# A change to a kernel

A Trainium2 kernel in Tile. Each change is traced through the code before it is run; then its result is given, and at the end why.

## The inputs

From the reference program:

~~~python
D_MODEL = 1024
BATCH = 1
SEQ = 512
DEPTH = 2
GRID_W = 64
CTX_LEN = 256
N_EVEN = (DEPTH + 1) // 2
N_ODD = DEPTH // 2
NA_HEADS = 8
HEAD_DIM = D_MODEL // (2 * NA_HEADS)
NA_WIDTH = NA_HEADS * HEAD_DIM
NA_WIN_H = 8
NA_WIN_W = 16
SC_WIDTH = D_MODEL - NA_WIDTH
SC_CONV = 3
HY_WIDTH = D_MODEL // 2
HY_ORDER = 2
HY_SHORT = 3
HY_BANDS = 16
HY_EMB = 1 + 2 * HY_BANDS
HY_FFN = 64
HY_TARGET = 1e-2
HY_FAST = 0.3
HY_SLOW = 1.5
HY_MAX_DECAY = math.log(HY_TARGET) / HY_FAST
HY_MIN_DECAY = math.log(HY_TARGET) / HY_SLOW
CF_WIDTH = D_MODEL - HY_WIDTH
CF_CONV_WIDTH = 31
EVEN_IN = 3 * NA_WIDTH + 3 * SC_WIDTH
ODD_IN = 3 * HY_WIDTH + 2 * CF_WIDTH
N_GROUPS = 4
EXPERTS_PER_GROUP = 4
N_EXPERTS = N_GROUPS * EXPERTS_PER_GROUP
TOP_K = 2
D_EXPERT = D_MODEL // 4
RMS_EPS = 1e-6
LN_EPS = 1e-5
NEG_INF = -1e30
kernel_name = 'hybrid_natten_hyena_conformer_hmoe_dit'
~~~

The reference program's inputs, by name, type and shape:

~~~text
x: float32 [1, 512, 1024]
c: float32 [1, 1024]
ctx: float32 [1, 256, 1024]
c_ctx: float32 [1024]
ada_w: float32 [2, 1024, 6144]
ada_b: float32 [2, 6144]
norm1_g: float32 [2, 1024]
norm2_g: float32 [2, 1024]
w_in_even: float32 [1, 1024, 3072]
qn_g: float32 [1, 64]
kn_g: float32 [1, 64]
na_rpb: float32 [1, 8, 15, 31]
sc_conv_w: float32 [1, 3, 512]
w_in_odd: float32 [1, 1024, 2560]
hy_short_w: float32 [1, 3, 1536]
hy_w1: float32 [1, 33, 64]
hy_b1: float32 [1, 64]
hy_w2: float32 [1, 64, 64]
hy_b2: float32 [1, 64]
hy_w3: float32 [1, 64, 2048]
hy_freq: float32 [1, 2, 64]
hy_bias: float32 [1, 2, 512]
cf_conv_w: float32 [1, 31, 512]
cf_conv_b: float32 [1, 512]
cf_ln_g: float32 [1, 512]
cf_ln_b: float32 [1, 512]
w_out: float32 [2, 1024, 1024]
moe_w_group: float32 [2, 1024, 4]
moe_b_group: float32 [2, 4]
moe_w_router: float32 [2, 1024, 16]
moe_b_router: float32 [2, 16]
moe_w_gate: float32 [2, 16, 1024, 256]
moe_w_up: float32 [2, 16, 1024, 256]
moe_w_down: float32 [2, 16, 256, 1024]
~~~

## The kernel

This version passes the check below. Parts that the changes do not touch are left out, as marked.

~~~python
import math
from contextlib import ExitStack
import numpy as np
import concourse.bass as bass
import concourse.tile as tile
from concourse import mybir
F32 = mybir.dt.float32
F32R = mybir.dt.float32r
F16 = mybir.dt.float16
I32 = mybir.dt.int32
AF = mybir.ActivationFunctionType
ALU = mybir.AluOpType
AX = mybir.AxisListType
PSUM = bass.MemoryType.PSUM
DRAM = bass.MemoryType.DRAM
RMS_EPS = 1e-6
LN_EPS = 1e-5
# ... lines 18 to 24 stand in the diff
NP1, NP2, NQ2, NQ3 = 8, 9, 10, 11
class Build:
    def __init__(self, tc, A, out, dbg=None, stop=99):
        self.tc, self.nc, self.A, self.out = tc, tc.nc, A, out
        self.dbg = dbg or {}
        self.stop = stop
    def D(self, name, ap):
        if name in self.dbg:
            self.nc.sync.dma_start(self.dbg[name], ap)
    def run(self):
        with ExitStack() as st:
            self.setup(st)
            with ExitStack() as s0:
                self.even(s0)
            self.odd_setup(st)
            with ExitStack() as s1:
                self.mid(s1, 0)
            with ExitStack() as s2:
                self.odd(s2)
            with ExitStack() as s3:
                self.mid(s3, 1)
    def pool(self, st, name, bufs=1, **kw):
        return st.enter_context(self.tc.tile_pool(name=name, bufs=bufs, **kw))
    def setup(self, st):
        nc, A = self.nc, self.A
        self.cp = self.pool(st, "cp")
        self.rawp = self.pool(st, "raw", 5)
# ... lines 52 to 54 left out
        self.ps = self.pool(st, "ps", 2, space=PSUM)
# ... lines 56 to 58 left out
        self.xd = self.dp.tile([512, 1024], F32, name="xd")
# ... lines 60 to 76 left out
    def mmt(self):
        return self.ps.tile([128, 512], F32, tag="mm", name="mm", bufs=4)
    def trt(self):
        return self.ps.tile([128, 512], F32, tag="tr", name="tr", bufs=2)
    def sct(self):
        return self.ps.tile([128, 512], F32, tag="sc", name="sc", bufs=2)
    def raw_load(self, src, view=None):
        raw = self.rawp.tile([128, 1024], F32, tag="raw", name="raw")
        dst = raw if view is None else view(raw)
        self.nc.sync.dma_start(dst, src)
        return raw
    def split(self, raw3, lo_engine=None):
        nc = self.nc
        sh = list(raw3.shape)
        hi = self.wp.tile(sh, F32R, tag="whi", name="whi")
        lo = self.wp.tile(sh, F32R, tag="wlo", name="wlo")
        nc.scalar.copy(hi, raw3)
        (lo_engine or nc.vector).tensor_tensor(lo, raw3, hi, op=ALU.subtract)
        return hi, lo
    def chunk(self, w, c0):
        res = []
        v = w.rearrange("(k p) c -> p k c", p=128)
        for u in range(4):
            raw = self.raw_load(v[:, 2 * u:2 * u + 2, c0:c0 + 512],
                                lambda r: r.rearrange("p (k c) -> p k c", k=2))
            res.append(self.split(raw.rearrange("p (k c) -> p k c", k=2)))
        return res
    def mm3(self, ps, lh, ll, rh, rl, first, last):
        nc = self.nc
        nc.tensor.matmul(ps, lh, rh, start=first, stop=False)
        nc.tensor.matmul(ps, lh, rl, start=False, stop=False)
        nc.tensor.matmul(ps, ll, rh, start=False, stop=last)
    def proj_tok(self, uh, ul, W, t, ks=range(8)):
        ps = self.mmt()
        for k in ks:
            wh, wl = W[k // 2]
            sl = slice(t * 128, t * 128 + 128)
            self.mm3(ps, uh[k][:, sl], ul[k][:, sl], wh[:, k % 2, :], wl[:, k % 2, :], k == ks[0], k == ks[-1])
        return ps
    def proj_ch(self, uh, ul, w, c0, lo_engine=None):
        v3 = lambda r: r.rearrange("p (k c) -> p k c", k=8)
        raw = self.raw_load(w.rearrange("(k p) c -> p k c", p=128)[:, :, c0:c0 + 128], v3)
        wh, wl = self.split(v3(raw), lo_engine)
        ps = self.mmt()
        for k in range(8):
            self.mm3(ps, wh[:, k, :], wl[:, k, :], uh[k], ul[k], k == 0, k == 7)
        return ps
    def rstd(self, ss, n, eps, name):
        nc = self.nc
        m = ss.shape[1]
        r = self.wk.tile([128, m], F32, name=name, tag=f"rs{m}", bufs=4)
        nc.vector.tensor_scalar(r, ss, 1.0 / n, eps, op0=ALU.mult, op1=ALU.add)
        r2 = self.wk.tile([128, m], F32, name=name, tag=f"rt{m}", bufs=4)
        self.last_pow = nc.gpsimd.tensor_tensor(r2, r, self.mhalf[:, :m], op=ALU.pow)
        return r2
    def inv_rms(self, x):
        nc = self.nc
        ss = self.wk.tile([128, 2], F32, tag="ss", name="ss", bufs=4)
# ... lines 135 to 140 left out
    def ada(self, l, j):
        nc, A = self.nc, self.A
        bias = self.wk.tile([128, 512], F32, tag="t2", name="adab")
        b = A["ada_b"]
        nc.gpsimd.dma_start(bias, bass.AP(tensor=b.tensor, offset=b.offset + l * 6144 + j * 2048,
                                          ap=[[512, 4], [0, 32], [1, 512]]))
        ps = self.mmt()
# ... lines 148 to 154 left out
        rows = self.ep2.tile([128, 512], F32, tag="adar", name="adar", bufs=1)
        nc.vector.tensor_tensor(rows, ps, bias, op=ALU.add)
# ... lines 157 to 163 left out
    def ada_first(self, q, bufs=None):
        nc, A = self.nc, self.A
        ps = self.trt()
        raws = []
        for s in range(2):
            for kh in range(2):
                src = A["ada_w"][0, kh * 512:kh * 512 + 512, s * 1024 + q * 256:s * 1024 + q * 256 + 256]
                raw = bufs[2 * s + kh] if bufs else self.rawp.tile([128, 1024], F32, tag="raw", name="raw")
                nc.sync.dma_start(raw.rearrange("p (k c) -> p k c", k=4), src.rearrange("(k p) c -> p k c", p=128))
                raws.append(raw)
# ... lines 174 to 179 left out
        nc.scalar.copy(rows[:, 0:256], ps[:, 0:256])
# ... lines 181 to 186 left out
        for s in range(2):
            i = 8 * s + 2 * q
            nc.vector.tensor_tensor(cols[:, i:i + 2, :], pt[:, 4 * s:4 * s + 4].rearrange("p (a b) -> p a b", b=2),
                                    self.adc[:, i:i + 2, None].to_broadcast([128, 2, 2]), op=ALU.add)
        nc.vector.scalar_tensor_tensor(cols[:, i:i + 2, :], cols[:, i:i + 2, :], 1.0,
                                       self.adc[:, 16 + 2 * q:18 + 2 * q, None].to_broadcast([128, 2, 2]),
                                       op0=ALU.add, op1=ALU.mult)
    def gain_rows(self, src, l, p0, rows):
        nc = self.nc
        g = self.wk.tile([128, 512], F32, tag="t2", name="gainr")
        nc.gpsimd.dma_start(g[p0:p0 + 64], bass.AP(tensor=src.tensor, offset=src.offset + l * 1024,
# ... lines 198 to 202 left out
        ps = self.trt()
# ... lines 204 to 208 left out
    def bcast(self, l, i, o):
        src = self.adad[l][i // 2][2 * (i % 2):2 * (i % 2) + 2, :].rearrange("a b -> (a b)")
        self.nc.gpsimd.dma_start(o, src.rearrange("(o n) -> o n", o=1).to_broadcast([128, 1024]))
# ... lines 212 to 222 left out
    def u_T(self, tiles, cols, i, hs, ls, ks, grid=False):
        nc = self.nc
        w = 128 * len(tiles)
        for k in ks:
# ... lines 227 to 233 left out
            nc.scalar.activation(hd, src, AF.Identity, bias=b, scale=a)
# ... lines 235 to 237 left out
            nc.vector.tensor_tensor(ls[k], u[:, :w], hs[k], op=ALU.subtract)
    def head_norm(self, ps, dst):
# ... lines 240 to 243 left out
        nc.vector.tensor_reduce(ss, sq.rearrange("p (h d) -> p h d", d=64), op=ALU.add, axis=AX.X)
        r = self.rstd(ss, 64, RMS_EPS, "rh")
        nc.vector.tensor_tensor(dst.rearrange("p (h d) -> p h d", d=64), ps.rearrange("p (h d) -> p h d", d=64),
                                r[:, :, None].to_broadcast([128, 8, 64]), op=ALU.mult)
    def tick(self, n):
        self.due += n
        while self.due >= 1:
            self.due -= 1
            if next(self.fill, self) is self:
                return
    def even(self, st):
        nc, A = self.nc, self.A
# ... lines 256 to 276 left out
        W = self.chunk(we, 512)
# ... lines 278 to 283 left out
        pk = [self.mmt() for _ in range(4)] + [self.sct() for _ in range(2)]
        pair = []
        for t in range(6):
            h, lo, i = (uh, ul, t) if t < 4 else (ch, cl, t - 4)
            pair.append((h, lo, slice(i * 128, i * 128 + 128)))
        for q in range(4):
# ... lines 290 to 294 left out
            for k in ks:
                for t, (h, lo, sl) in enumerate(pair):
                    self.mm3(pk[t], h[k][:, sl], lo[k][:, sl], W[k // 2][0][:, k % 2, :], W[k // 2][1][:, k % 2, :],
# ... lines 298 to 310 left out
        self.fill, self.due = rest(), 0
        W = self.chunk(we, 1024)
        for t in range(4):
            nc.scalar.copy(vt[:, t, :], self.proj_tok(uh, ul, W, t))
            self.tick(PRE[0])
        nc.gpsimd.dma_start(vs[0:64, :, :], vt[64:128, 0:3, :])
        nc.gpsimd.dma_start(vs[64:128, :, :], vt[0:64, 1:4, :])
        for t in range(2):
            nc.scalar.copy(vt[:, 4 + t, :], self.proj_tok(ch, cl, W, t))
            self.tick(PRE[0])
        W = self.chunk(we, 0)
        for t in range(4):
            self.head_norm(self.proj_tok(uh, ul, W, t), qn[t])
            self.tick(PRE[0])
        def rel_bias(c):
            for i, b in enumerate(bias[2 * (c % 2):2 * (c % 2) + 2]):
                nc.gpsimd.dma_start(b[:, 0:3, :], A["rpb"][2 * c + i])
                b4 = b[:, 0:3, :].rearrange("p a (k r) -> p a k r", r=8)
                nc.gpsimd.tensor_tensor(b4, b4, mask[:, :, :, None].to_broadcast([128, 3, 32, 8]), op=ALU.add)
        def prep(c):
# ... lines 331 to 334 left out
            for n0, tiles in ((0, kn[0:4]), (512, kn[4:6])):
# ... lines 336 to 339 left out
                for i in range(2):
                    r = slice(64 * i, 64 * i + 64)
                    nc.scalar.activation(ks[0:64, i, n0:n0 + w], pt[r, :w], AF.Copy, scale=gq[r, 1:2])
                    nc.vector.scalar_tensor_tensor(ks[64:128, i, n0:n0 + w], pt[r, :w], gq[r, 1:2],
                                                   ks[0:64, i, n0:n0 + w], op0=ALU.mult, op1=ALU.subtract)
# ... lines 345 to 347 left out
            for i in range(2):
                r = slice(64 * i, 64 * i + 64)
                nc.scalar.activation(qs[0:64, i, 0, :], pt[r, :], AF.Copy, scale=gq[r, 0:1])
                nc.vector.scalar_tensor_tensor(qs[0:64, i, 1, :], pt[r, :], gq[r, 0:1], qs[0:64, i, 0, :],
                                               op0=ALU.mult, op1=ALU.subtract)
                nc.gpsimd.tensor_copy(qs[64:128, i, :, :], qs[0:64, i, :, :])
            return qs, ks, bs
        with self.tc.issue_after(self.last_pow.ins):
# ... lines 356 to 358 left out
        for s in range(4):
            gb = ep2.tile([128, 512], F32, tag="gb", name="gb", bufs=1)
            nc.scalar.copy(gb, self.proj_ch(uh, ul, we, 1536 + s * 128))
            self.tick(PRE[1])
            gc = ep2.tile([128, 512], F32, tag="gc", name="gc", bufs=1)
            nc.scalar.copy(gc, self.proj_ch(uh, ul, we, 2048 + s * 128))
            self.tick(PRE[1])
            m = ep2.tile([128, 528], F32, tag="cm", name="cm", bufs=1)
# ... lines 367 to 369 left out
            self.tick(PRE[1])
# ... lines 371 to 377 left out
            nc.scalar.copy(yc[0][:, s, :], o)
            nc.vector.tensor_tensor(yc[1][:, s, :], o, yc[0][:, s, :], op=ALU.subtract)
# ... lines 380 to 383 left out
        def scores(qk, j):
            qs, ks, bs = qk
            pes = []
            for i in range(2):
                s = self.sct()
# ... lines 389 to 394 left out
                pe = ep2.tile([128, 512], F32, tag="pe", name="pe", bufs=4)
                nm = ep2.tile([128, 1], F32, tag="nm", name="nm", bufs=4)
# ... lines 397 to 399 left out
                z = ep2.tile([128, 1], F32, tag="z", name="z", bufs=4)
                nc.scalar.activation(pe, pe, AF.Exp, bias=nm, scale=-1.0, accum_out=z)
                pes.append((pe, z))
            return pes
        def values(c, j, pes, pv):
            pts = []
            for i, (pe, z) in enumerate(pes):
# ... lines 407 to 411 left out
                pT = ep2.tile([128, 4, 128], F32, tag="pT", name="pT", bufs=3)
                if i == 0:
                    nc.scalar.copy(pT.rearrange("p a b -> p (a b)"), tp)
                else:
                    nc.vector.tensor_copy(pT.rearrange("p a b -> p (a b)"), tp)
                pts.append(pT)
            for bl in range(4):
                for i in range(2):
                    h = 2 * c + i
                    v = vblk[j][bl] if bl < 2 else vt[:, 2 + bl, :]
                    nc.tensor.matmul(pv[64 * i:64 * i + 64, j * 128:j * 128 + 128], v[:, h * 64:h * 64 + 64],
# ... lines 423 to 425 left out
        for n in range(16):
            c, j = n // 4, n % 4
            if j == 0:
                pv = self.mmt()
            if j == 1 and c < 3:
                qk2 = prep(c + 1)
            if j == 3 and c < 3:
                qk = qk2
                if c < 2:
                    rel_bias(c + 2)
            nxt = scores(qk, (j + 1) % 4) if n < 15 else None
            self.tick(PRE[2])
            if n == 13:
                for _ in self.fill:
                    pass
                self.W0 = self.chunk(A["w_out"][0], 0)
            values(c, j, pes, pv)
            pes = nxt
            if j == 3:
                nc.scalar.copy(ya[0][:, c, :], pv)
                nc.vector.tensor_tensor(ya[1][:, c, :], pv, ya[0][:, c, :], op=ALU.subtract)
        self.yh = [ya[0][:, s, :] for s in range(4)] + [yc[0][:, s, :] for s in range(4)]
        self.yl = [ya[1][:, s, :] for s in range(4)] + [yc[1][:, s, :] for s in range(4)]
    def fwd_dft(self, D, se, sd, dst, pool):
        nc = self.nc
# ... lines 451 to 468 stand in the diff
        op = self.oc = self.pool(st, "oc")
        self.Dm = op.tile([128, 12, 128], F32, name="D")
        nc.gpsimd.dma_start(self.Dm, A["dft"])
        tcol = op.tile([128, 4], F32, name="tcol")
        nc.gpsimd.dma_start(tcol, A["tcol"])
        self.tcol = tcol
        self.inv = op.tile([128, 2, 4], F32, name="inv")
        self.hsw = op.tile([128, 3, 12], F32, name="hsw")
        nc.gpsimd.dma_start(self.hsw, A["hsw"])
        self.hb = op.tile([128, 2, 4], F32, name="hb")
        nc.gpsimd.dma_start(self.hb, A["hb"])
        self.cf = op.tile([128, 4, 34], F32, name="cf")
        nc.gpsimd.dma_start(self.cf, A["cf"])
        self.onec = op.tile([128, 1], F32, name="onec")
        nc.gpsimd.memset(self.onec, 1.0)
        self.big = op.tile([128, 4, 512], F32, name="big")
        self.ed = op.tile([128, 4, 2, 256], F32, name="ed")
    def filters(self, pool):
        self.fp = pool
        yield from self.filter_hidden()
        self.T = {}
        nc = self.nc
        decay = self.big[:, 0:2, :].rearrange("p a (b c) -> p (a b) c", b=2)
        for h in range(2):
            dl = self.fp.tile([128, 512], F32, tag="f2", bufs=2, name="delta")
            nc.gpsimd.dma_start(dl[:, 0:256], self.A["delta"][0:1, h * 256:h * 256 + 256].to_broadcast([128, 256]))
            for r in range(4):
                nc.scalar.activation(decay[:, r, :], dl[:, 0:256], AF.Exp, scale=self.tcol[:, r:r + 1])
            for o in range(2):
                yield from self.taps(o, h, decay)
    def taps(self, o, h, decay):
        nc, A = self.nc, self.A
# ... lines 501 to 503 left out
        acc = self.fp.tile([128, 512], F32, name="tacc", tag="tacc", bufs=1)
        hv = self.hid.rearrange("p (m r) -> p r m", r=4)
        for r in range(4):
            ps = self.sct()
            nc.tensor.matmul(ps, hv[:, r, :], w3, start=True, stop=True)
            er = ed[:, r].rearrange("p a b -> p (a b)")
            nc.vector.tensor_tensor(ed[:, r], ps.rearrange("p (a b) -> p a b", a=2),
                                    decay[:, r, None, :].to_broadcast([128, 2, 256]), op=ALU.mult)
            if r == 0:
                nc.scalar.activation(acc, er, AF.Abs)
            else:
                ab = self.fp.tile([128, 512], F32, tag="f2", bufs=2, name="ab")
# ... lines 516 to 519 left out
        ps = self.sct()
# ... lines 521 to 525 left out
        for r in range(4):
            e = self.fp.tile([128, 256], F32, tag="e1", name="e1", bufs=2)
            nc.gpsimd.tensor_tensor(e, ed[:, r, 0, :], ed[:, r, 1, :], op=ALU.add)
            nc.gpsimd.tensor_tensor(ed[:, r, 1, :], ed[:, r, 0, :], ed[:, r, 1, :], op=ALU.subtract)
# ... lines 530 to 534 left out
    def filter_hidden(self):
        nc, A = self.nc, self.A
        w = self.fp.tile([64, 512], F32, tag="tacc", name="fw", bufs=1)
# ... lines 538 to 541 left out
        zT = self.fp.tile([33, 512], F32, tag="f2", bufs=2, name="zT")
# ... lines 543 to 545 left out
        for i, w in enumerate((w1, w2)):
            ps = self.sct()
            nc.tensor.matmul(ps[0:64, :], w, h, start=True, stop=True)
            a = self.fp.tile([64, 512], F32, tag="f2", bufs=2, name="arg")
            nc.vector.tensor_scalar(a, ps[0:64, :], fb[:, i:i + 1], fb[:, 2 + i:3 + i], op0=ALU.add, op1=ALU.mult)
            n = self.fp.tile([64, 512], F32, tag="f2", bufs=2, name="turns")
# ... lines 552 to 560 left out
    def short_conv(self, ps, hsw, j, dst):
# ... lines 562 to 565 left out
        nc.scalar.copy(pad[:, 1:513], ps)
        o = self.wk.tile([128, 512], F32, tag="t2", name="sc")
        nc.scalar.activation(o, pad[:, 1:513], AF.Copy, scale=hsw[:, 1, j:j + 1])
        nc.vector.scalar_tensor_tensor(o, pad[:, 0:512], hsw[:, 0, j:j + 1], o, op0=ALU.mult, op1=ALU.add)
        mr = "p (m r) -> p m r"
        nc.vector.scalar_tensor_tensor(dst.rearrange("p (r m) -> p m r", r=4), pad[:, 2:514].rearrange(mr, r=4),
                                       hsw[:, 2, j:j + 1], o.rearrange(mr, r=4), op0=ALU.mult, op1=ALU.add)
    def long_conv(self, D, Di, src, T, A_, yout):
        nc = self.nc
        ur = self.odd2.tile([128, 4, 256], F32, tag="ur", name="ur", bufs=1)
        for j in range(2):
# ... lines 577 to 579 left out
            nc.scalar.copy(ur[:, :, j * 128:j * 128 + 128], pt.rearrange("p (r c) -> p r c", r=4))
# ... lines 581 to 591 left out
        nc.vector.tensor_tensor(tr, tr, t1, op=ALU.subtract)
# ... lines 593 to 595 left out
        nc.gpsimd.tensor_tensor(vz, T[:, :, 0:2, :], T[:, :, 2:4, :], op=ALU.subtract)
        nc.vector.tensor_tensor(T[:, :, 0, :], uw[:, :, 0, :], uw[:, :, 1, :], op=ALU.add)
        nc.vector.tensor_tensor(T[:, :, 2, :], uw[:, :, 0, :], uw[:, :, 1, :], op=ALU.subtract)
        nc.vector.tensor_tensor(T[:, 0, 1, :], vz[:, 0, 0, :], vz[:, 1, 1, :], op=ALU.subtract)
        nc.vector.tensor_tensor(T[:, 1, 1, :], vz[:, 1, 0, :], vz[:, 0, 1, :], op=ALU.add)
        nc.vector.tensor_tensor(T[:, 0, 3, :], vz[:, 0, 0, :], vz[:, 1, 1, :], op=ALU.add)
        nc.vector.tensor_tensor(T[:, 1, 3, :], vz[:, 1, 0, :], vz[:, 0, 1, :], op=ALU.subtract)
        for j in range(2):
            ps = self.sct()
# ... lines 605 to 609 left out
    def conformer(self, s, ca, g, cf):
# ... lines 611 to 617 left out
        a0, a1 = ca, self.odd2.tile([128, 512], F32, tag="cacc", name="cacc", bufs=1)
        nc.vector.tensor_scalar(a0, pad[:, 0:512], cf[:, s, 0:1], cf[:, s, 31:32], op0=ALU.mult, op1=ALU.add)
        nc.gpsimd.tensor_scalar(a1, pad[:, 1:513], cf[:, s, 1:2], None, op0=ALU.mult)
        for t in range(2, 31):
            if t % 3:
                nc.vector.scalar_tensor_tensor(a0, pad[:, t:t + 512], cf[:, s, t:t + 1], a0, op0=ALU.mult, op1=ALU.add)
            else:
                tm = self.odd2.tile([128, 512], F32, tag="cg", name="tapm")
                nc.scalar.activation(tm, pad[:, t:t + 512], AF.Copy, scale=cf[:, s, t:t + 1])
                nc.gpsimd.tensor_tensor(a1, a1, tm, op=ALU.add)
        nc.vector.tensor_tensor(a0, a0, a1, op=ALU.add)
    def odd(self, st):
        nc, A = self.nc, self.A
# ... lines 631 to 644 left out
        def hyena(i, dst, s):
            self.short_conv(P(i * 512 + s * 128), hsw, 4 * i + s, dst[:, s, :])
        def conf(s):
            nc.scalar.copy(ca[:, s, :], P(1536 + s * 128))
            self.conformer(s, ca[:, s, :], P(2048 + s * 128), cf)
        def chain(o, h):
            T, inv = self.T[o, h], self.inv[:, o, 2 * h:2 * h + 2]
            src = [(v if o == 0 else x1)[:, 2 * h + j, :] for j in range(2)]
            A_ = self.odd2.tile([128, 2, 4, 256], F32, tag="Af", name="Af", bufs=1)
            def yout(j, ps):
                ch = 2 * h + j
                t = self.odd2.tile([128, 512], F32, tag="zt", name="zt")
                nc.scalar.activation(t, src[j], AF.Copy, scale=hb[:, o, ch:ch + 1])
# ... lines 658 to 660 left out
                else:
# ... lines 662 to 665 left out
                    nc.scalar.copy(yz[0][:, ch, :], z)
                    nc.vector.tensor_tensor(yz[1][:, ch, :], z, yz[0][:, ch, :], op=ALU.subtract)
            self.long_conv(D, Di, src, T, A_, yout)
        x2 = yz = None
        for w in ORDER.split():
# ... lines 671 to 698 left out
        for s in range(4):
            nc.vector.tensor_tensor(ca[:, s, :], ca[:, s, :], rs, op=ALU.mult)
            y = self.wk.tile([128, 512], F32, tag="t2", name="y")
            nc.scalar.activation(y.rearrange("p (c r) -> p r c", r=8), ca[:, s, :].rearrange("p (r c) -> p r c", r=8),
                                 AF.Silu, bias=cf[:, s, 33:34], scale=cf[:, s, 32:33])
            nc.scalar.copy(yc[0][:, s, :], y)
            nc.vector.tensor_tensor(yc[1][:, s, :], y, yc[0][:, s, :], op=ALU.subtract)
# ... lines 706 to 708 left out
    def mid(self, st, l):
        nc, A = self.nc, self.A
        mp = self.pool(st, f"mid{l}")
        m2 = self.pool(st, f"midb{l}", 2)
        xr = [mp.tile([128, 1024], F32, name=f"xr{t}") for t in range(4)]
        xsrc = A["x_p"] if l == 0 else self.xd
        for t in range(4):
            nc.sync.dma_start(xr[t], xsrc[t * 128:t * 128 + 128, :])
        gb = [self.bp.tile([128, 2, 1024], F32, tag="b8", name="gb") for _ in range(2)]
        g1b, b2b, a2b, g2b = [gb[i // 2][:, i % 2, :] for i in range(4)]
        for i, o in enumerate((g1b, b2b, a2b, g2b)):
            self.bcast(l, 2 + i, o)
        wr = mp.tile([128, 8, 20], F32, name="wr")
        nc.gpsimd.dma_start(wr, A["wr"][l])
        cst = mp.tile([128, 20], F32, name="cst")
        nc.gpsimd.dma_start(cst, A["br"][l:l + 1, :].to_broadcast([128, 20]))
        ab = mp.tile([128, 2, 8], F32, name="ab")
        for i in range(2):
            src = self.adad[l][2 - i][2 * i:2 * i + 2, :]
            nc.gpsimd.dma_start(ab[:, i, :], src.rearrange("a (q p) -> p (a q)", p=128))
        self.route_setup(mp)
        pc = self.trt()
        for k in range(8):
            nc.tensor.matmul(pc[:, 0:20], ab[:, 1, k:k + 1].to_broadcast([128, 128]), wr[:, k, :],
                             start=(k == 0), stop=(k == 7))
        nc.vector.tensor_tensor(cst, cst, pc[:, 0:20], op=ALU.add)
# ... lines 735 to 740 stand in the diff
        xe = [mp.tile([128, 1024], F32, name=f"xe{i}") for i in range(2)]
        for n in range(2):
            W = self.W0 if l == 0 and n == 0 else self.chunk(A["w_out"][l], n * 512)
            sl = slice(n * 512, n * 512 + 512)
            for t in range(4):
                ps = self.proj_tok(self.yh, self.yl, W, t, (4, 5, 6, 7, 0, 1, 2, 3) if l else range(8))
                tmp = self.wk.tile([128, 512], F32, tag="t2", name="tmp")
                nc.vector.tensor_tensor(tmp, ps, g1b[:, sl], op=ALU.mult)
                nc.vector.tensor_tensor(xr[t][:, sl], xr[t][:, sl], tmp, op=ALU.add)
                pt = self.trt()
                for k in range(4):
                    nc.tensor.transpose(pt[:, k * 128:k * 128 + 128],
                                        xr[t][:, (4 * n + k) * 128:(4 * n + k) * 128 + 128], self.ident)
                junk = self.wk.tile([128, 512], F32, tag="t2", name="junk")
                nc.scalar.activation(junk, xr[t][:, sl], AF.Square, accum_out=ss[:, t, n:n + 1])
                xT = self.wk.tile([128, 4, 128], F32, tag="t2", name="xT")
                nc.scalar.copy(xT.rearrange("p a b -> p (a b)"), pt)
                lp = lps[:, (4 * n + t) * 20:(4 * n + t) * 20 + 20]
# ... lines 759 to 772 stand in the diff
        lg = mp.tile([128, 4, 20], F32, name="lg")
        nc.vector.tensor_tensor(lg, lps[:, 80:160].rearrange("p (a b) -> p a b", a=4), lg0, op=ALU.add)
# ... lines 775 to 795 stand in the diff
                nc.vector.tensor_tensor(xr[t], xr[t], y, op=ALU.add)
            if l == 0:
                nc.sync.dma_start(self.xd[t * 128:t * 128 + 128, :], xr[t])
            else:
                o = self.out.rearrange("(r c) d -> c r d", r=8)[16 * t:16 * t + 16]
                nc.sync.dma_start(o, xr[t])
        if l == 0:
            xn = self.unit_rms(xr, xe + [m2.tile([128, 1024], F32, tag="hm", name="xn") for _ in range(2)])
# ... lines 804 to 821 stand in the diff
        sh = [128, 4, 4]
        m = pool.tile([128, 4], F32, name="fm" + nm)
        nc.vector.tensor_reduce(m, v, op=ALU.max, axis=AX.X)
        eq = pool.tile(sh, F32, name="fe" + nm)
        c = pool.tile([128, 4], F32, name="fc" + nm)
        nc.vector.tensor_tensor(eq, v, m[:, :, None].to_broadcast(sh), op=ALU.is_ge)
        nc.vector.tensor_tensor(eq, eq, self.desc4[:, None, :].to_broadcast(sh), op=ALU.mult)
        nc.vector.tensor_reduce(c, eq, op=ALU.max, axis=AX.X)
        nc.vector.tensor_tensor(eq, eq, c[:, :, None].to_broadcast(sh), op=ALU.is_ge)
        return m, eq
    def route_setup(self, pool):
        nc, A = self.nc, self.A
        K = pool.tile([128, 320], F32, name="rk")
# ... lines 835 to 842 stand in the diff
        tt = nc.vector.tensor_tensor
        G, E = lg[:, :, 0:4], lg[:, :, 4:20].rearrange("p t (g e) -> p t g e", g=4)
        s44, s444, s816 = [128, 4, 4], [128, 4, 4, 4], [128, 4, 2, 16]
        gm, og = self.first_max(G, "g", pool)
        me = f(s444, "me")
        tt(me, E, og[:, :, :, None].to_broadcast(s444), op=ALU.mult)
        es = f(s44, "es")
        nc.vector.tensor_reduce(es, me.rearrange("p t g e -> p t e g"), op=ALU.add, axis=AX.X)
        m1, o1 = self.first_max(es, "a", pool)
        es2 = f(s44, "es2")
        nc.vector.scalar_tensor_tensor(es2, o1, -3.0e38, es, op0=ALU.mult, op1=ALU.add)
        m2, o2 = self.first_max(es2, "b", pool)
        O = f(s816, "oh")
        for k, o in ((0, o1), (1, o2)):
            tt(O[:, :, k].rearrange("p t (g e) -> p t g e", g=4), og[:, :, :, None].to_broadcast(s444),
               o[:, :, None, :].to_broadcast(s444), op=ALU.mult)
        M = f([128, 4, 16], "M", F16)
        tt(M, O[:, :, 0], O[:, :, 1], op=ALU.add)
        pp = lps[:, 192:256]
        for t in range(4):
            for u in range(t + 1):
                nc.tensor.matmul(pp[:, 16 * t:16 * t + 16], self.tri[:, int(u < t), :], M[:, u, :],
                                 start=(u == 0), stop=(u == t))
        eg, gs, d, wt = f(s44, "eg"), f([128, 4], "gs"), f([128, 4], "d21"), f([128, 4, 2], "wtk")
        tt(d, m2, m1, op=ALU.subtract)
        tt(eg, G, gm[:, :, None].to_broadcast(s44), op=ALU.subtract)
        nc.scalar.activation(d, d, AF.Exp)
        nc.scalar.activation(eg, eg, AF.Exp)
# ... lines 871 to 910 stand in the diff
        for lim in (255.5, 383.5):
            nc.vector.scalar_tensor_tensor(dst, src, lim, dst, op0=ALU.is_gt, op1=ALU.add)
# ... lines 913 to 940 stand in the diff
        for h in range(2):
            pt = self.trt()
            for k in range(4):
                nc.tensor.transpose(pt[:, k * 128:k * 128 + 128], xe[:, (4 * h + k) * 128:(4 * h + k) * 128 + 128], self.ident)
# ... lines 945 to 950 stand in the diff
        dsrc = one(A["moe_w_down"][l]).rearrange("(k p) c -> p k c", p=128)
        ps = self.mmt()
        for u in range(4):
# ... lines 954 to 960 stand in the diff
        a = m2.tile([128, 256], F32, tag="act", name="act")
        nc.scalar.activation(a, ps[:, 0:256], AF.Silu)
        nc.vector.tensor_tensor(a, a, ps[:, 256:512], op=ALU.mult)
        pt = self.trt()
        for k in range(2):
            nc.tensor.transpose(pt[:, k * 128:k * 128 + 128], a[:, k * 128:k * 128 + 128], self.ident)
        at = m2.tile([128, 2, 2, 128], F32R, tag="at", name="at")
        hi = at[:, 0].rearrange("p a b -> p (a b)")
        nc.scalar.copy(hi, pt[:, 0:256])
        nc.vector.tensor_tensor(at[:, 1].rearrange("p a b -> p (a b)"), pt[:, 0:256], hi, op=ALU.subtract)
        dw = []
        for k in range(2):
            raw = self.raw_load(dsrc[:, k, :])
            dw.append(self.split(raw))
        o = m2.tile([128, 1024], F32, tag="hm", name="eo")
        for n in range(2):
            ps = self.mmt()
            sl = slice(n * 512, n * 512 + 512)
            for k in range(2):
                self.mm3(ps, at[:, 0, k, :], at[:, 1, k, :], dw[k][0][:, sl], dw[k][1][:, sl], k == 0, k == 1)
            nc.vector.scalar_tensor_tensor(o[:, sl], ps, wt, g2b[:, sl], op0=ALU.mult, op1=ALU.mult)
        return nc.gpsimd.indirect_dma_start(out=self.yd[l][:, :], out_offset=bass.IndirectOffsetOnAxis(ap=di, axis=0),
                                            in_=o, in_offset=None, bounds_check=1023, oob_is_err=False)
def lay(i):
# ... lines 985 to 989 left out
    d["ccol"] = c(np.stack([g["c"].reshape(8, 128).T, g["c_ctx"].reshape(8, 128).T], axis=1))
# ... lines 991 to 993 left out
    d["adc"] = c(np.concatenate([g["ada_b"][0, :2048].reshape(16, 128), g["norm1_g"][0].reshape(8, 128)], axis=0).T)
    d["norm2_g"] = g["norm2_g"]
    d["w_in_even"] = g["w_in_even"][0]
    d["qkg"] = c(np.stack([np.tile(g["qn_g"][0], 2), np.tile(g["kn_g"][0], 2)], axis=1))
    qr = np.arange(8)
    pat = []
    for base, w0 in ((0, 0), (16, 8), (48, 32)):
        dc = np.clip((w0 + np.arange(32))[None, :] - (base + np.arange(16))[:, None], -15, 15) + 15
        dr = np.arange(8)[None, :] - qr[:, None] + 7
        b = g["na_rpb"][0][:, dr[None, :, None, :], dc[:, None, :, None]]
        pat.append(b.reshape(8, 128, 256))
    d["rpb"] = c(np.stack(pat, axis=2))
    d["scw"] = c(g["sc_conv_w"][0].reshape(3, 4, 128).transpose(2, 0, 1))
    d["w_out"] = g["w_out"]
    d["w_in_odd"] = g["w_in_odd"][0]
    fb = np.stack([g["hy_b1"][0], g["hy_b2"][0], g["hy_freq"][0, 0], g["hy_freq"][0, 1]], axis=1)
    d["fb"] = c(fb)
    d["hy_w1"] = g["hy_w1"][0]
    d["hy_w2"] = g["hy_w2"][0]
    d["hy_w3"] = c(g["hy_w3"][0].reshape(64, 2, 2, 512))
    d["hsw"] = c(g["hy_short_w"][0].reshape(3, 12, 128).transpose(2, 0, 1))
    d["hb"] = c(g["hy_bias"][0].reshape(2, 4, 128).transpose(2, 0, 1))
    cf = np.concatenate([g["cf_conv_w"][0], g["cf_conv_b"], g["cf_ln_g"], g["cf_ln_b"]], axis=0)
    d["cf"] = c(cf.reshape(34, 4, 128).transpose(2, 1, 0))
    wr = np.concatenate([g["moe_w_group"], g["moe_w_router"]], axis=2)
    d["wr"] = c(wr.reshape(2, 8, 128, 20).transpose(0, 2, 1, 3))
    d["br"] = c(np.concatenate([g["moe_b_group"], g["moe_b_router"]], axis=1))
    for n in ("moe_w_gate", "moe_w_up", "moe_w_down"):
        d[n] = g[n]
    return d
def consts():
# ... lines 1025 to 1035 stand in the diff
    w = (f32(2.0 * math.pi) * np.arange(512, dtype=f32) / f32(512)).astype(f32)
    bands = np.linspace(1e-4, 15, 16, dtype=f32)
    bw = (bands[:, None] * w[None, :]).astype(f32)
    d["zT"] = np.concatenate([t[None], np.cos(bw), -np.sin(bw)]).astype(f32)
    d["tcol"] = np.ascontiguousarray(-t.reshape(128, 4))
    d["delta"] = np.abs(np.linspace(math.log(1e-2) / 1.5, math.log(1e-2) / 0.3, 512, dtype=f32))[None]
    th = 2.0 * math.pi * (np.arange(128) + 0.5) / 1024.0
    n = 4 * np.arange(128)[:, None] + np.arange(4)[None, :]
    ang = n[:, :, None] * th
    cs, sn = np.cos(ang), np.sin(ang)
    d["dft"] = np.concatenate([cs, -sn, -cs[:, 1:3], sn[:, 2:4]], axis=1).astype(f32)
    d["idft"] = np.ascontiguousarray(np.stack([cs, -sn], axis=2).transpose(3, 1, 2, 0) / 512.0).astype(f32)
    t = np.zeros((128, 2, 128), np.float16)
    t[:, 0, :] = np.arange(128)[:, None] < np.arange(128)[None, :]
    t[:, 1, :] = 1
    d["tri"] = t
    d["ident"] = np.eye(128, dtype=np.float32)
    s = np.zeros((128, 4, 2), np.float32)
    for a in range(4):
        s[32 * a, a, 0] = 1
        s[32 * a + 1, a, 1] = 1
    d["sel"] = s
    s2 = np.zeros((128, 2, 2), np.float32)
    for a in range(4):
# ... lines 1060 to 1063 left out
    for base, w0 in ((0, 0), (16, 8), (48, 32)):
        qc = base + np.arange(16)
        kc = w0 + np.arange(32)
# ... lines 1067 to 1069 left out
        m.append(np.repeat(v, 8, axis=0))
    d["mask"] = np.ascontiguousarray(np.stack(m, axis=1))
# ... lines 1072 to 1085 left out
~~~

## The check

Each version is built for the chip and then run in the instruction-level simulator with its race detector on. The run must end, and the outputs must be finite and agree with the reference within bounds. A version can fail by a data race, a semaphore race, a deadlock, NaN or inf, wrong values, a read of memory that it has not written, or a refusal by the build. The simulator fills memory that was never written with NaN and refuses most reads of bytes that still belong to an earlier tile. Tile gives a tile its slot at its first write; tiles of one tag take their slots in the order in which the code first writes them, while other ready work may be reordered; a deadlock over slots is found when the kernel is built.

## Change 1, to the kernel above

~~~diff
--- before.py
+++ after.py
@@ -18,7 +18,7 @@
 WIN0 = (0, 64, 192, 256)
 PAT = (0, 1, 1, 2)
 PRE = (0.7, 0.8, 1.5)
-FILT = (12, 3)
+FILT = (3, 2)
 ORDER = 'v0 v1 p0 p1 A0 c0 v2 v3 p2 p3 A1 c1 x0 x1 c2 B0 c3 x2 x3 B1'
 TWO_PI = (6.28125, 0.0019350051879882812, float(2.0 * math.pi - 6.28125 - 0.0019350051879882812))
 P_, Q_ = (0, 1, 2, 3), (4, 5, 6, 7)
@@ -451,18 +451,17 @@
         plan = ((((P_[0], 0), (P_[2], 2)), ((P_[0], 0), (NP2, 2)), ((P_[1], 1), (P_[3], 3)), ((Q_[1], 1), (NQ3, 3))),
                 (((Q_[0], 0), (Q_[2], 2)), ((Q_[0], 0), (NQ2, 2)), ((Q_[1], 1), (Q_[3], 3)), ((NP1, 1), (P_[3], 3))))
         for c, s in enumerate((se, sd)):
-            banks = []
-            for b in range(2):
+            b2 = pool.tile([128, 512], F32, tag="f2", name="b2", bufs=2)
+            for b in (1, 0):
                 ps = self.sct()
                 for g in range(2):
                     for n, (mat, r) in enumerate(plan[c][2 * b + g]):
                         nc.tensor.matmul(ps[:, g * 256:g * 256 + 256], D[:, mat, :], s[:, r, :],
                                          start=(n == 0), stop=(n == 1))
-                banks.append(ps)
-            b2 = pool.tile([128, 512], F32, tag="f2", name="b2", bufs=2)
-            nc.scalar.copy(b2, banks[1])
-            nc.vector.tensor_tensor(dst[:, c, 0:2, :].rearrange("p a b -> p (a b)"), banks[0], b2, op=ALU.add)
-            nc.vector.tensor_tensor(dst[:, c, 2:4, :].rearrange("p a b -> p (a b)"), banks[0], b2, op=ALU.subtract)
+                if b:
+                    nc.scalar.copy(b2, ps)
+            nc.vector.tensor_tensor(dst[:, c, 0:2, :].rearrange("p a b -> p (a b)"), ps, b2, op=ALU.add)
+            nc.vector.tensor_tensor(dst[:, c, 2:4, :].rearrange("p a b -> p (a b)"), ps, b2, op=ALU.subtract)
             yield
     def odd_setup(self, st):
         nc, A = self.nc, self.A
@@ -735,6 +734,7 @@
         wa = mp.tile([128, 8, 20], F32, name="wa")
         nc.vector.tensor_tensor(wa, wr, ab[:, 0, :, None].to_broadcast([128, 8, 20]), op=ALU.mult)
         lps = self.sct()
+        self.fill, self.due = (self.filters(mp) if l == 0 else iter(())), 0
         ss = mp.tile([128, 4, 2], F32, name="ss")
         lg0 = mp.tile([128, 4, 20], F32, name="lg0")
         rr = mp.tile([128, 4, 1], F32, name="rr")
@@ -759,14 +759,16 @@
                 for k in range(4):
                     nc.tensor.matmul(lp, xT[:, k, :], wa[:, 4 * n + k, :], start=(k == 0), stop=(k == 3))
                 if n == 0:
+                    self.tick(FILT[0])
                     continue
                 nc.vector.tensor_tensor(ss[:, t, 0:1], ss[:, t, 0:1], ss[:, t, 1:2], op=ALU.add)
                 nc.vector.tensor_scalar(ss[:, t, 0:1], ss[:, t, 0:1], 1.0 / 1024, RMS_EPS, op0=ALU.mult, op1=ALU.add)
                 r = rr[:, t, :]
                 nc.gpsimd.tensor_tensor(r, ss[:, t, 0:1], self.mhalf[:, 0:1], op=ALU.pow)
                 hm = m2.tile([128, 1024], F32, tag="hm", name="hm")
-                nc.vector.scalar_tensor_tensor(hm, xr[t], r, a2b, op0=ALU.mult, op1=ALU.mult)
-                nc.gpsimd.tensor_tensor(hm, hm, b2b, op=ALU.add)
+                nc.scalar.activation(hm, xr[t], AF.Copy, scale=r)
+                nc.gpsimd.tensor_tensor(hm, hm, a2b, op=ALU.mult)
+                last = nc.gpsimd.tensor_tensor(hm, hm, b2b, op=ALU.add)
                 nc.sync.dma_start(self.hd[l][t * 128:t * 128 + 128, :], hm)
             if n == 0:
                 nc.vector.tensor_copy(lg0.rearrange("p a b -> p (a b)"), lps[:, 0:80])
@@ -775,21 +777,23 @@
         nc.vector.tensor_tensor(lg, lg, rr.to_broadcast([128, 4, 20]), op=ALU.mult)
         nc.vector.tensor_tensor(lg, lg, cst[:, None, :].to_broadcast([128, 4, 20]), op=ALU.add)
         R = self.route(mp, lg, lps, xe)
-        self.fill, self.due = (self.filters(mp) if l == 0 else iter(())), 0
-        self.tick(FILT[0])
         scat = []
         for b in range(16):
-            self.tick(FILT[1])
-            scat.append(self.expert(l, m2, xe[b % 2], g2b, R["gi"][:, b:b + 1], R["di"][:, b:b + 1], R["wt"][:, b:b + 1], b))
+            with self.tc.issue_after(self.routed.ins):
+                self.tick(FILT[1])
+            args = (l, m2, xe[b % 2], g2b, R["gi"][:, b:b + 1], R["di"][:, b:b + 1], R["wt"][:, b:b + 1], b)
+            if b:
+                scat.append(self.expert(*args))
+            else:
+                with self.tc.issue_after(last.ins):
+                    scat.append(self.expert(*args, nc.gpsimd))
             for s in scat[:-1]:
                 self.tc.declare_no_dep(scat[-1].ins, s.ins, reason="rows of another expert")
             if b == 0:
                 self.extra_list(mp, R)
-            if b == 7:
-                self.extra_blocks(l, m2, xe[0], g2b, R)
-                scat = []
         for _ in self.fill:
             pass
+        self.extra_blocks(l, m2, xe[0], g2b, R)
         for t in range(4):
             for k in range(2):
                 y = self.raw_load(self.yd[l][k * 512 + t * 128:k * 512 + t * 128 + 128, :])
@@ -804,18 +808,21 @@
             self.uh, self.ul = self.u_tiles(4, "u1")
             self.u_T(xn, self.cols[1], 0, self.uh, self.ul, range(8), grid=True)
     def extra_blocks(self, l, m2, xe, g2b, R):
-        nc = self.nc
-        nx = nc.values_load(R["xi"][0:1, 0:1], min_val=0, max_val=7)
+        nc, nx, xi = self.nc, R["nx"], R["xi"]
+        SP, DVE = mybir.EngineType.SP, mybir.EngineType.DVE
+        xt = self.gather(l, xe, R["gi"][:, 16:17])
         with self.tc.If(nx > 0):
-            with self.tc.For_i(0, nx, 1) as i:
-                e = nc.values_load(R["xi"][0:1, bass.ds(i + 1, 1)], engines=[mybir.EngineType.SP], min_val=0, max_val=15)
-                col = nc.values_load(R["xi"][0:1, bass.ds(i + 8, 1)], engines=[mybir.EngineType.DVE], min_val=0, max_val=63)
+            e = nc.values_load(xi[0:1, 1:2], engines=[SP], min_val=0, max_val=15)
+            self.ffn(l, m2, xt, g2b, R["di"][:, 16:17], R["wt"][:, 16:17], e)
+        with self.tc.If(nx > 1):
+            with self.tc.For_i(1, nx, 1) as i:
+                e = nc.values_load(xi[0:1, bass.ds(i + 1, 1)], engines=[SP], min_val=0, max_val=15)
                 gi = m2.tile([128, 1], I32, name="gix")
                 di = m2.tile([128, 1], I32, name="dix")
                 wt = m2.tile([128, 1], F32, name="wtx")
-                nc.vector.tensor_copy(gi, R["gi"][:, bass.ds(col, 1)])
-                nc.vector.tensor_copy(di, R["di"][:, bass.ds(col, 1)])
-                nc.vector.tensor_copy(wt, R["wt"][:, bass.ds(col, 1)])
+                nc.vector.tensor_copy(gi, R["gi"][:, bass.ds(i + 16, 1)])
+                nc.vector.tensor_copy(di, R["di"][:, bass.ds(i + 16, 1)])
+                nc.vector.tensor_copy(wt, R["wt"][:, bass.ds(i + 16, 1)])
                 self.expert(l, m2, xe, g2b, gi, di, wt, e)
     def first_max(self, v, nm, pool):
         nc = self.nc
@@ -835,8 +842,8 @@
         nc.gpsimd.dma_start(K, A["rk"])
         self.tri = pool.tile([128, 2, 128], F16, name="tri")
         nc.gpsimd.dma_start(self.tri, A["tri"])
-        self.iota128, self.iota64, self.desc4 = K[:, 0:128], K[:, 128:192], K[:, 192:196]
-        self.iota16, self.tokv, self.iota7 = K[:, 196:212], K[:, 228:236], K[:, 236:243]
+        self.iota128, self.iota24, self.desc4 = K[:, 0:128], K[:, 128:152], K[:, 192:196]
+        self.iota16, self.tokv = K[:, 196:212], K[:, 228:236]
     def route(self, pool, lg, lps, xe):
         nc = self.nc
         f = lambda sh, n, dt=F32: pool.tile(sh, dt, name=n)
@@ -871,40 +878,49 @@
         tmp, P, vb, q, e1 = f(s816, "rtmp"), f([128, 4, 2], "P"), f([128, 4, 2], "vb"), f([128, 4, 2], "q"), f([128, 4, 2], "ex1")
         tt(tmp, O, self.iota16[:, None, None, :].to_broadcast(s816), op=ALU.mult)
         nc.vector.tensor_reduce(e1, tmp, op=ALU.add, axis=AX.X)
+        cn = lps[:, 256:272]
+        for u in range(4):
+            nc.tensor.matmul(cn, self.tri[:, 1, :], M[:, u, :], start=(u == 0), stop=(u == 3))
+        c1, xb, cs = f([128, 16], "c1"), f([128, 16], "xb"), f([128, 16], "cs")
         tt(tmp, O, pp.rearrange("p (t o e) -> p t o e", t=4, o=1).to_broadcast(s816), op=ALU.mult)
         nc.vector.tensor_reduce(P, tmp, op=ALU.add, axis=AX.X)
+        nc.vector.tensor_scalar(c1, cn, -1.0, None, op0=ALU.add)
+        self.over(xb, c1)
+        nc.vector.tensor_tensor_scan(cs, xb, xb, 0.0, op0=ALU.add, op1=ALU.bypass)
         self.over(q, P)
         nc.vector.scalar_tensor_tensor(P, q, -128.0, P, op0=ALU.mult, op1=ALU.add)
-        oh, rv = [x.rearrange("p (a b) -> p a b", b=128) for x in xe]
+        oh, rv = xe[0].rearrange("p (a b) -> p a b", b=128), xe[1][:, 0:384].rearrange("p (a b) -> p a b", b=48)
         s8 = lambda n: [128, 8, n]
         fl = lambda x: x.rearrange("p a b -> p (a b)")[:, :, None]
         tt(oh, self.iota128[:, None, :].to_broadcast(s8(128)), fl(P).to_broadcast(s8(128)), op=ALU.is_equal)
-        nc.vector.scalar_tensor_tensor(vb, e1, 2.0, q, op0=ALU.mult, op1=ALU.add)
+        tt(c1, cs, xb, op=ALU.subtract)
+        tt(tmp, O, c1[:, None, None, :].to_broadcast(s816), op=ALU.mult)
+        nc.vector.tensor_reduce(vb, tmp, op=ALU.add, axis=AX.X)
+        tt(vb, vb, q, op=ALU.add)
+        tt(vb, vb, e1, op=ALU.subtract)
         nc.vector.tensor_scalar(q, q, 0.5, None, op0=ALU.is_gt)
         nc.vector.scalar_tensor_tensor(vb, vb, 15.0, q, op0=ALU.add, op1=ALU.mult)
         tt(vb, vb, e1, op=ALU.add)
-        tt(rv[:, :, 0:64], self.iota64[:, None, :].to_broadcast(s8(64)), fl(vb).to_broadcast(s8(64)), op=ALU.is_equal)
+        tt(rv[:, :, 0:24], self.iota24[:, None, :].to_broadcast(s8(24)), fl(vb).to_broadcast(s8(24)), op=ALU.is_equal)
         nc.vector.tensor_reduce(gs, eg, op=ALU.add, axis=AX.X)
         nc.vector.scalar_tensor_tensor(gs, d, 1.0, gs, op0=ALU.add, op1=ALU.mult)
         nc.vector.reciprocal(wt[:, :, 0], gs)
         tt(wt[:, :, 1], wt[:, :, 0], d, op=ALU.mult)
-        tt(rv[:, :, 64:128], rv[:, :, 0:64], fl(wt).to_broadcast(s8(64)), op=ALU.mult)
-        tt(rv[:, :, 0:64], rv[:, :, 0:64], self.tokv[:, :, None].to_broadcast(s8(64)), op=ALU.mult)
-        pv = self.sct()
+        tt(rv[:, :, 24:48], rv[:, :, 0:24], fl(wt).to_broadcast(s8(24)), op=ALU.mult)
+        tt(rv[:, :, 0:24], rv[:, :, 0:24], self.tokv[:, :, None].to_broadcast(s8(24)), op=ALU.mult)
+        pv = lps[:, 384:432]
         for i in range(8):
-            nc.tensor.matmul(pv[:, 0:128], oh[:, i, :], rv[:, i, :], start=(i == 0), stop=(i == 7))
-        sv = f([128, 128], "sv")
-        nc.vector.tensor_copy(sv, pv[:, 0:128])
-        df, g = f([128, 64], "df"), f([128, 64], "g")
-        di, gi = f([128, 64], "di", I32), f([128, 64], "gi", I32)
-        nc.vector.tensor_scalar(df, sv[:, 0:64], 0.5, 8192.0, op0=ALU.is_lt, op1=ALU.mult)
-        nc.vector.scalar_tensor_tensor(df, sv[:, 0:64], -1.0, df, op0=ALU.add, op1=ALU.add)
+            nc.tensor.matmul(pv, oh[:, i, :], rv[:, i, :], start=(i == 0), stop=(i == 7))
+        df, g = f([128, 24], "df"), f([128, 24], "g")
+        sw, di, gi = f([128, 24], "sw"), f([128, 24], "di", I32), f([128, 24], "gi", I32)
+        nc.vector.tensor_copy(g, pv[:, 0:24])
+        nc.vector.tensor_scalar(df, g, 0.5, 8192.0, op0=ALU.is_lt, op1=ALU.mult)
+        nc.vector.scalar_tensor_tensor(df, g, -1.0, df, op0=ALU.add, op1=ALU.add)
         nc.vector.tensor_scalar(g, df, 511.5, -512.0, op0=ALU.is_gt, op1=ALU.mult)
         tt(gi, g, df, op=ALU.add)
-        nc.vector.tensor_copy(di, df)
-        for u in range(4):
-            nc.tensor.matmul(lps[:, 256:272], self.tri[:, 1, :], M[:, u, :], start=(u == 0), stop=(u == 3))
-        return dict(di=di, gi=gi, wt=sv[:, 64:128], cnt=lps[0:1, 256:272])
+        self.routed = nc.vector.tensor_copy(di, df)
+        nc.vector.tensor_copy(sw, pv[:, 24:48])
+        return dict(di=di, gi=gi, wt=sw, cs=cs)
     def over(self, dst, src):
         nc = self.nc
         nc.vector.tensor_scalar(dst, src, 127.5, None, op0=ALU.is_gt)
@@ -913,28 +929,20 @@
     def extra_list(self, pool, R):
         nc = self.nc
         f = lambda sh, n, dt=F32: pool.tile(sh, dt, name=n)
-        c1, xb = f([1, 16], "c1"), f([1, 16], "xb")
-        nc.vector.tensor_scalar(c1, R["cnt"], -1.0, None, op0=ALU.add)
-        self.over(xb, c1)
-        cs = f([1, 16], "cs")
-        nc.vector.tensor_tensor_scan(cs, xb, xb, 0.0, op0=ALU.add, op1=ALU.bypass)
-        xi, xf = f([1, 16], "xi", I32), f([1, 16], "xf")
-        xc, xd = f([1, 7, 16], "xc"), f([1, 7, 16], "xdd")
-        i7 = self.iota7[0:1, :, None].to_broadcast([1, 7, 16])
-        nc.vector.memset(xf, 0.0)
+        cs = R["cs"][0:1, :]
+        xi, xf, xc = f([1, 8], "xi", I32), f([1, 8], "xf"), f([1, 7, 16], "xc")
         nc.vector.tensor_copy(xf[:, 0:1], cs[:, 15:16])
-        nc.vector.tensor_tensor(xc, cs[:, None, :].to_broadcast([1, 7, 16]), i7, op=ALU.is_le)
+        nc.vector.tensor_tensor(xc, cs[:, None, :].to_broadcast([1, 7, 16]),
+                                self.iota24[0:1, 0:7, None].to_broadcast([1, 7, 16]), op=ALU.is_le)
         nc.vector.tensor_reduce(xf[:, 1:8], xc, op=ALU.add, axis=AX.X)
-        nc.vector.tensor_tensor(xd, xc, xb[:, None, :].to_broadcast([1, 7, 16]), op=ALU.mult)
-        nc.vector.tensor_reduce(xf[:, 8:15], xd, op=ALU.add, axis=AX.X)
-        nc.vector.tensor_tensor(xf[:, 8:15], self.iota7[0:1, :], xf[:, 8:15], op=ALU.subtract)
         nc.vector.tensor_scalar(xf[:, 1:8], xf[:, 1:8], 15.0, None, op0=ALU.min)
-        nc.vector.scalar_tensor_tensor(xf[:, 8:15], xf[:, 1:8], 3.0, xf[:, 8:15], op0=ALU.mult, op1=ALU.add)
-        nc.vector.tensor_scalar(xf[:, 8:15], xf[:, 8:15], 16.0, 63.0, op0=ALU.add, op1=ALU.min)
         nc.vector.tensor_copy(xi, xf)
+        R["nx"] = nc.values_load(xi[0:1, 0:1], min_val=0, max_val=7)
         R["xi"] = xi
-    def expert(self, l, m2, xe, g2b, gi, di, wt, e):
-        nc, A = self.nc, self.A
+    def expert(self, l, m2, xe, g2b, gi, di, wt, e, lo=None):
+        return self.ffn(l, m2, self.gather(l, xe, gi), g2b, di, wt, e, lo)
+    def gather(self, l, xe, gi):
+        nc = self.nc
         nc.gpsimd.indirect_dma_start(out=xe, out_offset=None, in_=self.hd[l][:, :],
                                      in_offset=bass.IndirectOffsetOnAxis(ap=gi, axis=0), bounds_check=511, oob_is_err=False)
         xt = self.bp.tile([128, 2, 8, 128], F32R, tag="b8", name="xt")
@@ -945,6 +953,9 @@
             hi = xt[:, 0, 4 * h:4 * h + 4, :].rearrange("p a b -> p (a b)")
             nc.scalar.copy(hi, pt)
             nc.vector.tensor_tensor(xt[:, 1, 4 * h:4 * h + 4, :].rearrange("p a b -> p (a b)"), pt, hi, op=ALU.subtract)
+        return xt
+    def ffn(self, l, m2, xt, g2b, di, wt, e, lo=None):
+        nc, A = self.nc, self.A
         one = (lambda w: w[e]) if isinstance(e, int) else (lambda w: w[bass.ds(e, 1)].rearrange("o a b -> (o a) b"))
         gsrc = one(A["moe_w_gate"][l]).rearrange("(k p) c -> p k c", p=128)
         usrc = one(A["moe_w_up"][l]).rearrange("(k p) c -> p k c", p=128)
@@ -954,7 +965,7 @@
             raw = self.rawp.tile([128, 2, 512], F32, tag="raw", name="raw")
             nc.sync.dma_start(raw[:, :, 0:256], gsrc[:, 2 * u:2 * u + 2, :])
             nc.sync.dma_start(raw[:, :, 256:512], usrc[:, 2 * u:2 * u + 2, :])
-            wh, wl = self.split(raw)
+            wh, wl = self.split(raw, lo)
             for k in range(2):
                 self.mm3(ps, xt[:, 0, 2 * u + k, :], xt[:, 1, 2 * u + k, :], wh[:, k, :], wl[:, k, :],
                          u == 0 and k == 0, u == 3 and k == 1)
@@ -1025,11 +1036,10 @@
     d = {}
     k = np.zeros((128, 320), np.float32)
     k[:, 0:128] = np.arange(128)
-    k[:, 128:192] = np.arange(64)
+    k[:, 128:152] = np.arange(24)
     k[:, 192:196] = [4, 3, 2, 1]
     k[:, 196:212] = np.arange(16)
     k[:, 228:236] = np.array([512 * (i % 2) + 128 * (i // 2) for i in range(8)]) + np.arange(128)[:, None] + 1
-    k[:, 236:243] = np.arange(7)
     d["rk"] = k
     f32 = np.float32
     t = np.linspace(0.0, 1.0, 512, dtype=f32)
~~~

### Trace

1. Hunks in order.
- `FILT` becomes (3, 2).
- `fwd_dft` takes one `sc` bank at a time, b = 1 then 0.
- `mid`: the filter generator starts before the n loop and ticks in n == 0; `hm` moves from one DVE op to ScalarE plus Pool; `expert` 0 gets `issue_after(last.ins)` and `nc.gpsimd`; `extra_blocks` moves after the loop.
- `extra_blocks`: the first extra block sits outside the loop, and columns are read at `i + 16`.
- `route_setup`: `iota24` replaces `iota64`.
- `route`: counts go in `lps[:, 256:272]`, lists in `lps[:, 384:432]`; 24 columns replace 64; `rv` shrinks to `xe[1][:, 0:384]`.
- `extra_list` shrinks to [1, 8]; `expert` splits into `gather` and `ffn`.
- `consts`: the iota has 24 entries and `iota7` goes.

2. Can the `sc` tag (two slots) lock up while `lps` lives through the n loop? The first tick follows `nc.tensor.matmul(lp, ...)`, so `lps` has slot A. In `fwd_dft`, b = 1 takes slot B, `nc.scalar.copy(b2, ps)` reads it, and b = 0 takes slot B after that copy. Both DVE ops then read b = 0. The printed `taps` and `filter_hidden` also use one bank at a time. No reader of slot B needs anything later than `lps`. The sign order is kept: b = 0 plus and minus b = 1. Closed by the copy placed inside the loop.

3. Do the groups inside the `lps` bank damage each other? The columns are 0:160 logits, 192:256 ranks, 256:272 counts and 384:432 lists, all below 512. The Trainium skill's page "PSUM — Partial Sum Buffer" states that a first matmul clears the bank's written bits but not its data, so only interleaved open groups lose sums. The counts need `M` and follow the rank groups in code; the list group needs `oh` and `rv`, which need counts and ranks. The groups finish one after another, and DVE reads of one tile are ordered against its matmuls by Tile. Closed.

4. `hm`: `nc.scalar.activation(hm, xr[t], AF.Copy, scale=r)`, then Pool multiplies by `a2b` and adds `b2b`. All operands are in SBUF and `r` is [128, 1]. The product order (x·r)·a2b is unchanged. `last` is the Pool add of t = 3, earlier in code than `expert` 0, so its edges point backwards. `self.routed` is set in `route` before the loop that names it. `split(raw, nc.gpsimd)` subtracts SBUF operands, legal on Pool. These close.

5. Index arithmetic. `cn` sums `M` over 512 tokens through the all-ones `tri`, so every partition holds the counts. For count 200, `c1` = 199 gives `xb` = 1; `cs` is the running sum and `c1 = cs - xb` the base. For a row of rank 130, q = 1 and P = 2; vb = base + 1 - e, then (vb + 15)·1 + e = base + 16. For q = 0, vb = e. The extras number at most 7, because the sum of floor((count - 1)/128) over 1024 assignments stays below 8; the columns end at 22, below 24. `extra_list` writes `xf[:, 0:1]` and `xf[:, 1:8]`, all 8 entries, before `xi` copies them. In `extra_blocks`, i runs from 1 to at most 6, so it reads `xi` index 7 and column 22. `R["nx"]` is set at b == 0, before use. Values close.

6. The lists: `g` copies `pv[:, 0:24]`. An empty place has g = 0, so df = 8191 and gi = 8191 - 512 = 7679. A place with token 5, choice 0 has g = 6, df = 5, gi = 5; choice 1 has df = 517 and gi = 5. Agrees with `bounds_check=511` and `1023`.

7. What does an empty place leave in `xe`? `gather` runs `indirect_dma_start(out=xe, ..., bounds_check=511, oob_is_err=False)`, so index 7679 copies nothing and that partition keeps its earlier bytes. The transposes then read `xe[:, (4 * h + k) * 128:...]` for h = 0, 1 and k = 0..3: all 128 partitions and all 1024 columns. So every byte of both buffers needs an earlier write.

8. Who writes them? `xe = [mp.tile([128, 1024], F32, name=f"xe{i}") for i in range(2)]` writes nothing. The n loop does not touch `xe`. In `route`, `oh` is all of `xe[0]`: 8 × 128 = 1024 columns, written by the `is_equal` op. So block 0 reads written bytes in empty rows.

9. For `xe[1]`, the old view was 8 × 128 columns: masks in 0:64 and weights in 64:128 of each, all 1024. The new view is `xe[1][:, 0:384]` with b = 48: masks in 0:24 and weights in 24:48 of each of 8 groups, 8 × 48 = 384. Columns 384 to 1023, 640 floats or 2560 bytes per partition, receive no write from `route`. No later printed line writes them before block 1: `extra_list` uses its own tiles, and block 0 gathers only into `xe[0]`.

10. First trips. b = 0 uses `xe[0]`: safe. b = 1 uses `xe[1]`, with `R["gi"][:, 1:2]`. The mean load is 1024 / 16 = 64 assignments per expert, so unless expert 1 has 128 or more, its last rows are empty; with 64, partitions 64 to 127 are skipped. At h = 0, k = 0..2 read columns 0 to 383, which hold `rv`. At k = 3 the transpose reads columns 384 to 511 of those partitions, bytes this tile never received. h = 1 reads columns 512 to 1023, likewise.

11. Could the bad rows be harmless since `di` is 8191 there and the scatter skips them? That would protect the output rows at best; the transposes still read the bytes. In layer 0, `mid0` opens after `even` closed its pools, so the region may hold bytes of earlier tiles or the NaN fill; addresses cannot be formed here. Either way no data has been stored under the name `xe1` in columns 384 to 1023 of those partitions before the read. A middle trip, b = 7, would meet the same rows wherever blocks 1, 3 and 5 left them unfilled.

12. Remaining places: `extra_blocks` gathers into `xe[0]`, wholly written. `ffn` takes `xt` directly with matching arguments. Nothing else open was found.

13. Forecast: the failure is the transposes in block 1 reading `xe[1][:, 384:1024]` on partitions whose gather index is out of bounds, on every schedule with fewer than 128 rows in expert 1. It shows first as a read of bytes never written or still belonging to an earlier tile; a NaN arising from the fill is the lesser form of it.

Verdict before the run: it reads memory that it has not written, or goes out of bounds (chance of passing: 5 in 100).

### Result

The version produced NaN or inf.

~~~text
NonfiniteError: tr_3679 has 9794 nonfinite elements, 29.888916015625%
~~~

## Trying a fix

Steps 9 and 10 found it: `xe[1][:, 384:1024]` is never written. 9794 of 32768 is 29.89%, and 32768 is 128 × 256, likely `pt[:, 0:256]` in `ffn`, where stale finite rows, likely large, overflow in the gate-up product. A repair can write those columns before block 1.

~~~diff
--- before.py
+++ after.py
@@ -891,4 +891,5 @@
         nc.vector.scalar_tensor_tensor(P, q, -128.0, P, op0=ALU.mult, op1=ALU.add)
         oh, rv = xe[0].rearrange("p (a b) -> p a b", b=128), xe[1][:, 0:384].rearrange("p (a b) -> p a b", b=48)
+        nc.vector.memset(xe[1][:, 384:1024], 0.0)
         s8 = lambda n: [128, 8, n]
         fl = lambda x: x.rearrange("p a b -> p (a b)")[:, :, None]
~~~

The memset fills the 640 columns that `rv` leaves, in both layers, and precedes block 1's gather in code, so Tile orders them. Empty rows then hold list values and zeros, as finite as the old masks, and their scatter index stays out of bounds. No tile or space is added. The remaining risk is a second fault after block 1, in `extra_blocks` or the odd layer, which this failure hid; that risk looks moderate. Chance of passing: 83 in 100.

The patched version passed the check.

The run confirms the cure: with the 640 columns written, block 1 reads only written bytes and no second fault shows. The patched version was not run on a chip. It gives up no part of the change. "never written" is too strong, since `gather` writes filled rows there. "stale finite rows" is a guess about bytes that no message shows, and the overflow itself stays unproven.

## Why change 1 failed

The rule comes from the code and the check's nonfinite test: a row that the bounds-checked gather skips keeps what the buffer held, so all 1024 columns need an earlier write. Before the change `rv` covered 8 × 128 columns and gave it. Chip harm is unclear: empty rows have `di` 8191, which the scatter's `bounds_check=1023` drops, and projections keep token rows apart.

The trace in hindsight. The cause was right, but the predicted symptom was not. Steps 7 to 10 decided it, and their numbers hold.

Step 13 is false where it says "It shows first as a read of bytes never written or still belonging to an earlier tile". The run reported nonfinite elements in a `tr` tile, near what that step called "the lesser form of it". But NaN from the fill would already stand in the `pt` of `gather`, which `nc.scalar.copy(hi, pt)` reads before `ffn`, so the count, 9794 of 32768, speaks against the fill as a source. Its total fits `pt[:, 0:256]`, which the later transposes in `ffn` fill, not the `pt` of `gather`, which is 128 × 512.

Step 11's doubt whether bad rows are harmless is settled for the check only: they stop the run. Which bytes stood there stays open. Step 2 rested partly on left-out lines of `taps` and `filter_hidden`. The trace named no second fault, and the patched version showed none.

To carry over. When a scratch view laid over a buffer is narrowed, check whether its old full-width write also initialised rows that a later bounds-checked gather may skip and a full-width read then uses.
